# A change to a kernel

A Trainium2 kernel in Tile for eight cores. Each change is traced through the code before it is run; then its result is given, and at the end why.

## The inputs

From the reference program:

~~~python
D_MODEL = 1024
BATCH = 1
SEQ = 512
DEPTH = 1
EPS = 1e-6
SGU_CHUNK = 128
SGU_GROUPS = 8
SGU_WIDTH = D_MODEL
SGU_GROUP_DIM = SGU_WIDTH // SGU_GROUPS
GLA_HEADS = 4
GLA_DK = D_MODEL // 2
GLA_DV = D_MODEL
GLA_HEAD_DK = GLA_DK // GLA_HEADS
GLA_HEAD_DV = GLA_DV // GLA_HEADS
GLA_LOWRANK = 16
GLA_GATE_NORMALIZER = 16.0
GLA_CHUNK = 64
D_FF = -(-(8 * D_MODEL) // (3 * 256)) * 256
IN_SIZES = (SGU_WIDTH, SGU_WIDTH, GLA_DK, GLA_DK, GLA_DV, GLA_DV, GLA_LOWRANK, D_MODEL, D_MODEL)
IN_COLS = 2 * SGU_WIDTH + 2 * GLA_DK + 2 * GLA_DV + GLA_LOWRANK + 2 * D_MODEL
kernel_name = "hybrid_gmlp_gla_gated_merge"
_drawn_inputs = setup_float32
def setup_float32(seed: int = 0) -> dict:
    key = jax.random.key(0)
    ks = jax.random.split(key, 24)
    L = DEPTH
    nrm = jax.random.normal
    def dense(k, fan_in, fan_out):
        return nrm(k, (L, fan_in, fan_out), jnp.float32) * fan_in ** -0.5
    def gain(k, d):
        return 1.0 + 0.05 * nrm(k, (L, d), jnp.float32)
    return {
        "x": nrm(ks[0], (BATCH, SEQ, D_MODEL), jnp.float32),
        "norm1_w": gain(ks[1], D_MODEL),
        "w_in": dense(ks[2], D_MODEL, IN_COLS),
        "b_in": 0.02 * nrm(ks[3], (L, IN_COLS), jnp.float32),
        "sgu_ln_w": gain(ks[4], SGU_WIDTH),
        "sgu_ln_b": 0.02 * nrm(ks[5], (L, SGU_WIDTH), jnp.float32),
        "sgu_w": 0.5 * SGU_CHUNK ** -0.5 * nrm(ks[6], (L, SGU_GROUPS, SGU_CHUNK, SGU_CHUNK), jnp.float32),
        "sgu_b": 1.0 + 0.1 * nrm(ks[7], (L, SGU_GROUPS, SGU_CHUNK), jnp.float32),
        "w_gk2": dense(ks[8], GLA_LOWRANK, GLA_DK),
        "b_gk": 0.1 * nrm(ks[9], (L, GLA_DK), jnp.float32),
        "gla_norm_w": gain(ks[10], GLA_HEAD_DV),
        "w_branch_a": dense(ks[11], SGU_WIDTH, D_MODEL),
        "w_branch_b": dense(ks[12], GLA_DV, D_MODEL),
        "w_out": dense(ks[13], D_MODEL, D_MODEL),
        "norm2_w": gain(ks[14], D_MODEL),
        "w_ffn_gate": dense(ks[15], D_MODEL, D_FF),
        "w_ffn_up": dense(ks[16], D_MODEL, D_FF),
        "w_ffn_down": dense(ks[17], D_FF, D_MODEL),
        "final_norm_w": 1.0 + 0.05 * nrm(ks[18], (D_MODEL,), jnp.float32),
    }
def setup_float32(seed=0):
    import zlib
    import numpy as np
    out = dict(_drawn_inputs(seed))
    spreads = {}
    factors = {'b_in': 3.514,
     'sgu_ln_w': 8.0,
     'sgu_ln_b': 38.011,
     'b_gk': 4.032,
     'gla_norm_w': 3.379,
     'sgu_b': 2.785,
     'norm2_w': 2.834}
    for name, (base, spread) in spreads.items():
        noise = np.random.default_rng([zlib.crc32(name.encode()), seed]).standard_normal(out[name].shape)
        drawn = base * np.exp(spread * noise) if base else spread * noise
        out[name] = __import__('jax').numpy.asarray(drawn.astype(out[name].dtype))
    for name, factor in factors.items():
        out[name] = (out[name] * factor).astype(out[name].dtype)
    return out
def setup_inputs():
    return {k: jnp.asarray(v).astype(jnp.bfloat16) for k, v in setup_float32(0).items()}
~~~

## The kernel

This version passes the check below. Parts that the changes do not touch are left out, as marked.

~~~python
import numpy as np
import ml_dtypes
import concourse.bass as bass
from concourse import mybir
BF = mybir.dt.bfloat16
F32 = mybir.dt.float32
U8 = mybir.dt.uint8
AF = mybir.ActivationFunctionType
ALU = mybir.AluOpType
AX = mybir.AxisListType
ALL = ("core_a", "core_b", "hbm")
EPS = 1e-6
# ... lines 13 to 18 stand in the diff
        "sgu_b": (None, ALL, None),
        "w_gk2": (None, None, ("core_a", "core_b")),
        "b_gk": (None, ("core_a", "core_b")),
        "gla_norm_w": (None, "hbm"),
        "w_branch_a": (None, None, ALL),
        "w_branch_b": (None, None, ALL),
        "w_out": (None, None, ALL),
        "norm2_w": (None, ALL),
        "w_ffn_gate": (None, None, ALL),
        "w_ffn_up": (None, None, ALL),
        "w_ffn_down": (None, None, ALL),
        "final_norm_w": (ALL,),
    }
def _table(nc):
# ... lines 33 to 36 left out
    cols = np.concatenate([low, np.ones_like(low), 1 - low, np.zeros_like(low)], axis=1)
    bf = np.concatenate([caus - low, cols], axis=1).astype(ml_dtypes.bfloat16)
    raw = np.concatenate([np.ascontiguousarray(bf).view(np.uint8), caus.astype(np.uint8)], axis=1)
    return nc.inline_tensor(np.ascontiguousarray(raw), name="tab"), bf.shape[1]
def kernel(tc, ins, outs):
    nc = tc.nc
    out = outs[0]
    tab_d, nbf = _table(nc)
    x = ins["x"][0]
    w_in = ins["w_in"][0]
    b_in = ins["b_in"]
    pe, act, dve, g, sp = nc.tensor, nc.scalar, nc.vector, nc.gpsimd, nc.sync
    with (
        tc.sbuf_pool(name="sb", bufs=1) as sb,
        tc.psum_pool(name="ps", bufs=8) as pp,
    ):
        def ps(shape=(128, 512), dtype=F32):
# ... lines 54 to 59 stand in the diff
        yb_all = [sbt([128, 8, 256], BF, f"yb_all{i}") for i in range(2)]
        mg_all = [sbt([128, 8, 256], BF, f"mg_all{i}") for i in range(2)]
        h_all = [sbt([128, 8, 256], BF, f"h_all{i}") for i in range(2)]
        hs_all = [sbt([128, 8, 2], F32, f"hs_all{i}") for i in range(2)]
# ... lines 64 to 71 stand in the diff
        ):
            nsem = [0]
            def send(dst, src, sem=None, pat="R p f -> S p R f", **kw):
                if sem is None:
                    sem = cc.sems[nsem[0]]
                    nsem[0] += 1
                return sem, cc.remote_dma_broadcast_einops(dst, src, remote_sem=sem, repeat=pat, **kw)
            def gather(dst, src):
                sem, inc = send(dst, src)
                cc.wait_inc(sem, inc, acquire=[dst])
            def gather2(dst, src, acc, part):
                if part[0] is None:
                    part[0] = send(dst, src)
                else:
                    sem, inc = part[0]
# ... lines 87 to 92 stand in the diff
            dve.memset(one16[:], 1.0)
            wz = sbt([128, 512], BF, "wz")
            dve.memset(wz[:], 0.0)
            mhalf = sbt([128, 4], F32, "mhalf")
            dve.memset(mhalf[:], -0.5)
# ... lines 98 to 129 stand in the diff
            def win(dst, off, n=128):
                sp.dma_start(dst, w_in[:, bass.ds(off, n)].rearrange("(k p) c -> p k c", p=128))
            win(wv[:, :, 0:128], own + V0)
            sp.dma_start(wv[:, :, 128:144], w_in[:, GL0:GL0 + 16].rearrange("(k p) c -> p k c", p=128))
            sp.dma_start(wgk2[0:16, :], ins["w_gk2"][0])
            sp.dma_start(wgk2[16:17, :], ins["b_gk"][:, :])
            sp.dma_start(vrow[0:1, 0:128], b_in[:, bass.ds(own + V0, 128)])
            sp.dma_start(vrow[0:1, 128:144], b_in[:, GL0:GL0 + 16])
# ... lines 138 to 178 stand in the diff
            wdv = ins["w_ffn_down"][0].rearrange("(r f) c -> f r c", r=8)
            def late_loads(j):
                fence(acs[0, j][:])
                if j == 0:
                    sp.dma_start(wd[:], wdv[0:256].rearrange("(p j) r c -> p r j c", j=2))
                else:
                    sp.dma_start(wd2[:].rearrange("p s c -> p (s c)"), wdv[256:352].rearrange("(p s) r c -> r p (s c)", p=16))
                    sp.dma_start(wf[:], ins["final_norm_w"].rearrange("(o c) -> o c", o=1).broadcast_to([128, 128]))
            bfv = tab[:, 0:2 * nbf].bitcast(BF)
            tri, cols = bfv[:, 0:128], bfv[:, 128:131]
            mask = tab[:, 2 * nbf:2 * nbf + 128]
            warm = ps()
            def dummy(n):
# ... lines 192 to 324 stand in the diff
            dve.tensor_copy(bco[:], pbc[:, 0:13])
            bhalf = sbt([128, 13], F32, "bhalf")
            dve.tensor_scalar(bhalf[:], pbc[:, 0:13], 0.5, None, ALU.mult)
            nwh = sbt([128, 1], F32, "nwh")
            dve.tensor_scalar(nwh[:], pbc[:, 9:10], 8.0, None, ALU.mult)
            cln = sbt([128, 1], F32, "cln")
            dve.tensor_scalar(cln[:], pbc[:, 11:12], 32.0, None, ALU.mult)
            CU, CR, CGA, CGB, CQ, CK, CN2, CLN, CLB = 0, 4, 5, 6, 7, 8, 10, 11, 12
            kb = sbt([128, 512], BF, "kb")
            qb = sbt([128, 512], BF, "qb")
# ... lines 335 to 349 stand in the diff
            eb = sbt([128, 512], BF, "eb")
            enb = sbt([128, 512], BF, "enb")
            es = sbt([128, 4, 3], F32, "es")
            pctf = pct[:].rearrange("p t c -> p (t c)")
            H = (slice(0, 256), slice(256, 512))
            act.activation(es[:], pcs[:, :, 0:3], AF.Exp, scale=-1.0 / 16)
            act.activation(enb[:, H[0]], pctf[:, H[0]], AF.Exp, scale=1.0 / 16)
            act.activation(eb[:, H[0]], pctf[:, H[0]], AF.Exp, scale=-1.0 / 16)
            act.activation(enb[:, H[1]], pctf[:, H[1]], AF.Exp, scale=1.0 / 16)
            act.activation(eb[:, H[1]], pctf[:, H[1]], AF.Exp, scale=-1.0 / 16)
            act.activation(dsp[:], one16[:, 0:1], AF.Gelu_apprx_tanh)
            kdec = sbt([128, 512], BF, "kdec")
# ... lines 362 to 371 stand in the diff
            pke = [None]
            pvg = [None] * 2
# ... lines 374 to 383 stand in the diff
                    sl = slice((2 * i + t2) * 128, (2 * i + t2) * 128 + 128)
                    pe.matmul(psc[:, t2, :], lhsT=kdec[:, sl], rhs=qdec[:, sl], start=True, stop=True)
                return psc
            def scev(i, psc):
                dve.copy_predicated(sc[:, 2 * i:2 * i + 2, :], mask.unsqueeze(1).broadcast_to([128, 2, 128]), psc[:])
            def ketr(t):
                pe.transpose(pke[0][:, t, :], kdec[:, t * 128:(t + 1) * 128], ident)
            pU = [None] * 3
            def umm(n):
                pU[n] = ps((128, 128))
                pe.matmul(pU[n][:], lhsT=keT[:, n, :], rhs=vg[:, n, :], start=True, stop=True)
# ... lines 395 to 403 left out
            def uhalf(i, ks=range(8)):
                if ks[0] == 0:
                    pu[i] = ps((128, 256))
                colmaj(pu[i], wu, i, ks)
                if ks[-1] == 7:
                    act.activation(gu[:, H[i]], pu[i][:], AF.Gelu_apprx_tanh, bias=bco[:, CU:CU + 1])
            smm = sbt([128, 8], F32, "smm")
            mu = sbt([128, 4], F32, "mu")
            m2 = sbt([128, 4], F32, "m2")
            var = sbt([128, 4], F32, "var")
# ... lines 414 to 420 stand in the diff
            decay(1)
            prow = ps((128, 128))
            pe.matmul(prow[:], lhsT=ones[:], rhs=wT[:], start=True, stop=True)
            btile = sbt([128, 128], F32, "btile")
            dve.scalar_tensor_tensor(btile[:], prow[:], bco[:, CLB:CLB + 1], bsgb[:], ALU.mult, ALU.add)
            vgmm(0)
# ... lines 427 to 461 stand in the diff
            ssr = [sbt([128, 2], F32, f"ssr{i}") for i in range(2)]
            def omat(i):
                po[i] = ps((128, 256))
                for t2 in range(2):
                    t = 2 * i + t2
                    pe.matmul(po[i][:, t2 * 128:t2 * 128 + 128], lhsT=vg[:, t, :], rhs=sc[:, t, :], start=True, stop=(t == 0))
                    if t:
                        pe.matmul(po[i][:, t2 * 128:t2 * 128 + 128], lhsT=sm[:, t - 1, :], rhs=qdec[:, t * 128:t * 128 + 128], start=False, stop=True)
                act.activation(osq[:, H[i]], po[i][:], AF.Square)
            def ssqm(i):
                pss = ps((128, 2))
                for t2 in range(2):
                    pe.matmul(pss[:, t2:t2 + 1], lhsT=osq[:, (2 * i + t2) * 128:(2 * i + t2 + 1) * 128], rhs=ones[:, 0:1], start=True, stop=True)
                return pss
            def ssqx(i, pss):
                dve.tensor_copy(ssr[i][:], pss[:])
                gather(ssq_all[i][:], ssr[i][:])
# ... lines 479 to 481 left out
            def rhalf(i, mid=None):
                pr = ps((128, 256))
                colmaj(pr, wr, i, range(0, 4))
                if mid:
                    mid()
                colmaj(pr, wr, i, range(4, 8))
                act.activation(thr[:, H[i]], pr[:], AF.Tanh, bias=bhalf[:, CR:CR + 1], scale=0.5)
                act.activation(rb[:, H[i]], pr[:], AF.Identity, bias=bco[:, CR:CR + 1])
            def srhalf(i):
                dve.scalar_tensor_tensor(sr[:, H[i]], thr[:, H[i]], 1.0, rb[:, H[i]], ALU.add, ALU.mult)
            def ogate(i):
                dve.scalar_tensor_tensor(og[i][:], po[i][:], nwh[:], sr[:, H[i]], ALU.mult, ALU.mult)
            th = {4: sbt([128, 512], BF, "th4"), 5: sbt([128, 512], BF, "th5")}
            def gate(j, w, i):
                c = CGA if j == 4 else CGB
# ... lines 497 to 504 stand in the diff
                s1 = sbt([128, 2], F32, f"sp{i}")
                rp = sbt([128, 2], F32, f"rp{i}")
                one = lambda o: ssq_all[i][:, bass.ds(o, 1), :].rearrange("p o f -> p (o f)")
                dve.scalar_tensor_tensor(s1[:], one(hp), 256 * 128 * EPS, one(hp + 1), ALU.add, ALU.add)
                powneg(rp[:], s1[:], 2)
                return rp
            dgp = {}
            def ybhalf_d(i, rp):
                for t2 in range(2):
                    dgp[i, t2] = sbt([128, 128], BF, f"dgp{i}{t2}")
                    dve.tensor_scalar(dgp[i, t2][:], ident, rp[:, t2:t2 + 1], None, ALU.mult)
            def ybhalf_b(i):
                prs = ps((128, 256))
                for t2 in range(2):
                    pe.matmul(prs[:, t2 * 128:(t2 + 1) * 128], lhsT=ones[:], rhs=dgp[i, t2][:], start=True, stop=True)
                for t2 in range(2):
                    sl = slice(t2 * 128, t2 * 128 + 128)
                    dve.tensor_tensor(yb[2 * i + t2][:], prs[:, sl], og[i][:, sl], ALU.mult)
                    gather(yb_all[i][:, :, sl], yb[2 * i + t2][:])
            def lnorm(t):
                dve.tensor_scalar(ln[:, t, :], gv[:, t, :], mu[:, t:t + 1], rv2[:, t:t + 1], ALU.subtract, ALU.mult)
            ya = [sbt([128, 256], BF, f"ya{i}") for i in range(2)]
            yt = [sbt([128, 2, 128], BF, f"yt{i}") for i in range(2)]
            def mixm(i):
                pm = ps((128, 2, 128))
                for t2 in range(2):
                    pe.matmul(pm[:, t2, :], lhsT=ln[:, 2 * i + t2, :], rhs=wT[:], start=True, stop=True)
                return pm
            def mixe(i, pm):
                dve.scalar_tensor_tensor(yt[i][:], pm[:], cln[:], btile[:].unsqueeze(1).broadcast_to([128, 2, 128]), ALU.mult, ALU.add)
# ... lines 535 to 561 stand in the diff
            ogate(1)
            ybhalf_d(1, r1)
            gate(4, wga, 0)
            gate(5, wgb, 0)
            ybhalf_b(1)
            load_up(0, yb[3][:])
            ma = [None, None]
            def abranch(i):
                p = ps((128, 256))
                for k in range(8):
                    pe.matmul(p[:], lhsT=wa[:, k, :], rhs=ya_all[i][:, k, :], start=(k == 0), stop=(k == 7))
                ma[i] = sbt([128, 256], BF, f"ma{i}")
                dve.scalar_tensor_tensor(ma[i][:], th[4][:, H[i]], 1.0, p[:], ALU.add, ALU.mult)
            pb = [None] * 4
            def bmm(t):
                i, sl = t // 2, slice((t % 2) * 128, (t % 2) * 128 + 128)
                pb[t] = ps((128, 128))
                for k in range(8):
                    pe.matmul(pb[t][:], lhsT=wb[:, k, :], rhs=yb_all[i][:, k, sl], start=(k == 0), stop=(k == 7))
            def bev(t):
                m = sbt([128, 128], BF, f"mb{t}")
                dve.scalar_tensor_tensor(m[:], th[5][:, t * 128:t * 128 + 128], 1.0, pb[t][:], ALU.add, ALU.mult)
                return m
            def merge(t, m):
                i, sl = t // 2, slice((t % 2) * 128, (t % 2) * 128 + 128)
                mg = sbt([128, 128], BF, f"mg{t}")
                dve.tensor_tensor(mg[:], m[:], ma[i][:, sl], ALU.add)
                gather(mg_all[i][:, :, sl], mg[:])
                return mg
            wf32 = sbt([128, 128], BF, "wf32")
            hT = [sbt([128, 256], BF, f"hT{i}") for i in range(2)]
            hsq = [sbt([128, 256], BF, f"hsq{i}") for i in range(2)]
            hx = [[None], [None]]
# ... lines 595 to 608 stand in the diff
                    pe.matmul(pst[:, t2:t2 + 1], lhsT=hsq[i][:, t2 * 128:(t2 + 1) * 128], rhs=ones[:, 0:1], start=True, stop=True)
                hsr = sbt([128, 2], F32, f"hsr{i}")
                dve.tensor_scalar(hsr[:], pst[:], 1.0 / 1024, EPS / 8, ALU.mult, ALU.add)
                gather(hs_all[i][:], hsr[:])
            rh = [sbt([128, 256], F32, f"rh{i}") for i in range(2)]
            hr = [sbt([128, 2], F32, f"hrs{i}") for i in range(2)]
            def hrstd_a(i):
                hsm = sbt([128, 2], F32, f"hsm{i}")
                hrs = hr[i]
                dve.tensor_reduce(hsm[:], hs_all[i][:].rearrange("p r s -> p s r"), AX.X, ALU.add)
                powneg(hrs[:], hsm[:], 2)
                dgs = []
                for t2 in range(2):
                    dgn = sbt([128, 128], BF, f"dgh{i}{t2}")
                    dve.tensor_scalar(dgn[:], ident, hrs[:, t2:t2 + 1], None, ALU.mult)
                    dgs.append(dgn)
                return dgs
            def hrstd_b(i, dgs):
                prh = ps((128, 256))
                for t2 in range(2):
                    pe.matmul(prh[:, t2 * 128:(t2 + 1) * 128], lhsT=ones[:], rhs=dgs[t2][:], start=True, stop=True)
                dve.tensor_copy(rh[i][:], prh[:])
            def ffn_mm(i, j, w, mid=None):
                p = ps((128, 256))
                for k in range(8):
                    if k == 5 and mid:
                        mid()
                    pe.matmul(p[:], lhsT=w[k // 4][:, k % 4, j:256:2], rhs=h_all[i][:, k, :], start=(k == 0), stop=(k == 7))
                return p
            def ftok_mm(i):
                p = [ps((128, 192)) for _ in range(2)]
                for c, w in ((0, wg_), (96, wup)):
                    for t2 in range(2):
                        for k in range(8):
                            pe.matmul(p[t2][:, c:c + 96], lhsT=h_all[i][:, k, t2 * 128:(t2 + 1) * 128], rhs=w[k // 4][:, k % 4, 256:352], start=(k == 0), stop=(k == 7))
                return p
            def ftok_ev(i, p):
                tk = []
                for t2 in range(2):
# ... lines 648 to 662 left out
            def fsend(i, j, src, pat="R p f -> S p R f"):
                sem = asem[i][0][0] if asem[i] and (i == 0 or j != 1) else None
                asem[i].append(send(act_all[i][j][:], src, sem, pat))
                if j == 1:
                    if i == 0:
                        cc.wait_inc(asem[i][0][0], sum(n for _, n in asem[i]), acquire=[a[:] for a in act_all[i]])
                    else:
                        cc.wait_inc(asem[i][0][0], asem[i][0][1] + asem[i][1][1], acquire=[act_all[i][0][:], act_all[i][2][:]])
                        cc.wait_inc(asem[i][2][0], asem[i][2][1], acquire=[act_all[i][1][:]])
# ... lines 672 to 705 left out
            tk = ftok_ev(0, tp)
# ... lines 707 to 720 left out
            tk = ftok_ev(1, tp)
# ... lines 722 to 728 left out
            def downmm(pd, t, c0, c1):
                i, sl = t // 2, slice((t % 2) * 128, (t % 2) * 128 + 128)
# ... lines 731 to 790 left out
~~~

## The check

Each version is built for the chip and then run in the instruction-level simulator with its race detector on. The run must end, and the outputs must be finite and agree with the reference within bounds. A version can fail by a data race, a semaphore race, a deadlock, NaN or inf, wrong values, a read of memory that it has not written, or a refusal by the build. The simulator fills memory that was never written with NaN and refuses most reads of bytes that still belong to an earlier tile. Tile gives a tile its slot at its first write; tiles of one tag take their slots in the order in which the code first writes them, while other ready work may be reordered; a deadlock over slots is found when the kernel is built.

## Change 1, to the kernel above

~~~diff
--- before.py
+++ after.py
@@ -13,6 +13,7 @@
 U0, V0, Q0, K0, VG0, R0, GL0, GA0, GB0 = 0, 1024, 2048, 2560, 3072, 4096, 5120, 5136, 6160
 def input_shard_spec():
     return {
+        "x": (None, ALL, None),
         "sgu_ln_w": (None, ALL),
         "sgu_ln_b": (None, ALL),
         "sgu_w": (None, ALL, None, None),
@@ -54,6 +55,8 @@
             return pp.tile(list(shape), dtype, name="ps")
         def sbt(shape, dtype, name):
             return sb.tile(list(shape), dtype, name=name)
+        xp = [sbt([128, 8, 128], BF, f"xp{c}") for c in range(4)]
+        xT_all = sbt([128, 8, 64], BF, "xT_all")
         stat_all = sbt([128, 8, 8], F32, "stat_all")
         ya_all = [sbt([128, 8, 256], BF, f"ya_all{i}") for i in range(2)]
         ssq_all = [sbt([128, 8, 2], F32, f"ssq_all{i}") for i in range(2)]
@@ -64,8 +67,8 @@
         act_all = [[sbt([128, n, 256], BF, f"act_all{i}{j}") for j, n in enumerate((8, 8, 6))] for i in range(2)]
         fin_all = [sbt([128, 8, 128], BF, f"fin_all{t}") for t in range(4)]
         fss_all = [sbt([128, 8, 2], F32, f"fss_all{t}") for t in range(4)]
-        shared = [stat_all, *ya_all, *ssq_all, *yb_all, *mg_all, *h_all, *hs_all, *act_all[0], *act_all[1], *fin_all, *fss_all]
-        NS = 25
+        shared = [*xp, xT_all, stat_all, *ya_all, *ssq_all, *yb_all, *mg_all, *h_all, *hs_all, *act_all[0], *act_all[1], *fin_all, *fss_all]
+        NS = 30
         with (
             tc.collective(replica_groups=[list(range(8))], shared_outs=[a[:] for a in shared], sems=NS) as cc,
             tc.manual_schedule(),
@@ -87,6 +90,8 @@
                     cc.wait_inc(sem, inc + send(dst, src, sem)[1], acquire=acc)
             def powneg(dst, src, n):
                 g.tensor_tensor(dst, src, mhalf[:, 0:n], ALU.pow)
+            rowA = sbt([128, 128], BF, "rowA")
+            dve.memset(rowA[:], 0.0)
             ones = sbt([128, 128], BF, "ones")
             dve.memset(ones[:], 1.0)
             one16 = sbt([128, 16], F32, "one16")
@@ -98,32 +103,30 @@
             ident = sbt([128, 128], BF, "ident")
             g.affine_select(ident[:], ones[:], [[-1, 128]], ALU.is_equal, 0.0, base=0, channel_multiplier=1)
             ident = ident[:]
-            x_sb = sbt([128, 4, 1024], BF, "x_sb")
+            xo = sbt([64, 1024], BF, "xo")
             tab = sbt([128, 2 * nbf + 128], U8, "tab")
-            rowA = sbt([128, 128], BF, "rowA")
             wgk2 = sbt([128, 128], BF, "wgk2")
             vrow = sbt([128, 144], BF, "vrow")
-            vgrow = sbt([128, 128], BF, "vgrow")
+            vgb = sbt([128, 128], BF, "vgb")
+            onef = sbt([64, 128], F32, "onef")
             rowB = sbt([128, 128], BF, "rowB")
             gl = sbt([128, 4, 128], BF, "gl")
             glT = sbt([128, 4, 128], BF, "glT")
-            for z in (rowA, rowB, vrow, wgk2, vgrow, gl):
+            dve.memset(rowB[:], 0.0)
+            for z in (vrow, wgk2, gl):
                 dve.memset(z[:], 0.0)
+            dve.memset(onef[:], 1.0)
             dve.memset(glT[:], 1.0)
             wsg = sbt([128, 128], BF, "wsg")
             bsgb = sbt([128, 128], BF, "bsgb")
             wv = sbt([128, 8, 144], BF, "wv")
             wkk, wq, wvg, wu, wr, wga, wgb, wa, wb, wo = (
                 sbt([128, 8, 128], BF, n) for n in ("wkk", "wq", "wvg", "wu", "wr", "wga", "wgb", "wa", "wb", "wo"))
+            sp.dma_start(xo[:], x[:, :])
+            act.dma_start(rowA[0:8, :], ins["norm1_w"][0].rearrange("(k p) -> k p", p=128))
             for d, n in ((rowB[9:10, :], "gla_norm_w"), (rowB[10:11, :], "norm2_w"), (rowB[11:12, :], "sgu_ln_w"), (rowB[12:13, :], "sgu_ln_b")):
-                g.dma_start(d, ins[n][:, :])
-            sp.dma_start(x_sb[:, 0, :], x[0:128, :])
-            act.dma_start(rowA[0:8, :], ins["norm1_w"][0].rearrange("(k p) -> k p", p=128))
-            sp.dma_start(x_sb[:, 1, :], x[128:256, :])
-            sp.dma_start(x_sb[:, 2, :], x[256:384, :])
-            sp.dma_start(x_sb[:, 3, :], x[384:512, :])
+                act.dma_start(d, ins[n][:, :])
             dsp = sbt([128, 1], F32, "dsp")
-            act.activation(dsp[:], one16[:, 0:1], AF.Gelu_apprx_tanh)
             pid = sp.partition_id()
             pidv = dve.partition_id()
             own = pid * 128
@@ -138,41 +141,43 @@
             def fence(ap):
                 sp.keepalive_nop([sp.lower_ap(ap)])
             win(wkk[:], (pid // 2) * 128 + K0)
-            win(wq[:], (pid // 2) * 128 + Q0)
             sp.dma_start(rowB[7:9, :], b_in[0, 2048:3072].rearrange("(j c) -> j c", c=512)[:, bass.ds((pid // 2) * 128, 128)])
             sp.dma_start(rowB[0:5, :], b_in[0, 0:5120].rearrange("(j c) -> j c", c=1024)[:, bass.ds(own, 128)])
             sp.dma_start(rowB[5:7, :], b_in[0, 5136:7184].rearrange("(j c) -> j c", c=1024)[:, bass.ds(own, 128)])
-            sp.dma_start(tab[:], tab_d[:, :])
-            win(wvg[:], own + VG0)
-            sp.dma_start(vgrow[0:1, :], b_in[:, bass.ds(own + VG0, 128)])
-            sp.dma_start(wsg[:], ins["sgu_w"][0, 0])
-            sp.dma_start(bsgb[:], ins["sgu_b"][0].broadcast_to([128, 128]))
-            fence(wkk[:])
-            win(wu[:], own + U0)
-            fence(wq[:])
-            win(wr[:], own + R0)
-            fence(wvg[:])
-            win(wga[:], own + GA0)
-            fence(wu[:])
-            win(wgb[:], own + GB0)
-            prev = [wr, wga, wgb]
+            xs = [sbt([128, 2, 64], BF, f"xs{c}") for c in range(4)]
+            def late_win():
+                fence(xs[3][:])
+                win(wq[:], (pid // 2) * 128 + Q0)
+                sp.dma_start(tab[:], tab_d[:, :])
+                win(wvg[:], own + VG0)
+                sp.dma_start(vgb[:], b_in[:, bass.ds(own + VG0, 128)].broadcast_to([128, 128]))
+                sp.dma_start(wsg[:], ins["sgu_w"][0, 0])
+                sp.dma_start(bsgb[:], ins["sgu_b"][0].broadcast_to([128, 128]))
+                fence(wq[:])
+                win(wu[:], own + U0)
+                fence(wvg[:])
+                win(wr[:], own + R0)
+                fence(wu[:])
+                win(wga[:], own + GA0)
+                fence(wr[:])
+                win(wgb[:], own + GB0)
+            prev = [wu, wga, wgb]
             def bulk(dst, src, tile):
                 fence(prev[0][:])
                 sp.dma_start(dst, src)
                 prev.pop(0)
                 prev.append(tile)
-            xc = sbt([128, 4, 128], BF, "xc")
             wd = sbt([128, 8, 2, 128], BF, "wd")
             wd2 = sbt([128, 6, 128], BF, "wd2")
             wg_ = [sbt([128, 4, 352], BF, f"wg{i}") for i in range(2)]
             wup = [sbt([128, 4, 352], BF, f"wup{i}") for i in range(2)]
             wf = sbt([128, 128], BF, "wf")
-            bulk(wa[:], ins["w_branch_a"][0].rearrange("(k p) c -> p k c", p=128), wa)
-            bulk(wb[:], ins["w_branch_b"][0].rearrange("(k p) c -> p k c", p=128), wb)
-            bulk(xc[:], x[:, bass.ds(own, 128)].rearrange("(t p) c -> p t c", p=128), xc)
-            bulk(wo[:], ins["w_out"][0].rearrange("(k p) c -> p k c", p=128), wo)
-            for h_ in range(2):
-                bulk(wg_[h_][:], ins["w_ffn_gate"][0].rearrange("(k p) c -> p k c", p=128)[:, 4 * h_:4 * h_ + 4], wg_[h_])
+            def bulk_all():
+                bulk(wa[:], ins["w_branch_a"][0].rearrange("(k p) c -> p k c", p=128), wa)
+                bulk(wb[:], ins["w_branch_b"][0].rearrange("(k p) c -> p k c", p=128), wb)
+                bulk(wo[:], ins["w_out"][0].rearrange("(k p) c -> p k c", p=128), wo)
+                for h_ in range(2):
+                    bulk(wg_[h_][:], ins["w_ffn_gate"][0].rearrange("(k p) c -> p k c", p=128)[:, 4 * h_:4 * h_ + 4], wg_[h_])
             def load_up(h_, after):
                 fence(after)
                 sp.dma_start(wup[h_][:], ins["w_ffn_up"][0].rearrange("(k p) c -> p k c", p=128)[:, 4 * h_:4 * h_ + 4])
@@ -192,133 +197,105 @@
                 for _ in range(n):
                     pe.matmul(warm[:], lhsT=wz[:, 0:128], rhs=wz[:], start=True, stop=True)
             dummy(5)
-            w1x = sbt([128, 8, 128], BF, "w1x")
-            pw1 = [ps((128, 4, 128)) for _ in range(2)]
-            for hh in range(2):
-                pe.matmul(pw1[hh][:], lhsT=rowA[:], rhs=ident[:, 4 * hh:4 * hh + 4].unsqueeze(2).broadcast_to([128, 4, 128]), start=True, stop=True)
-            xnT = sbt([128, 8, 512], BF, "xnT")
-            ss = sbt([128, 4], F32, "ss")
-            ssb = sbt([128, 4], F32, "ssb")
-            ss2 = sbt([128, 4], F32, "ss2")
-            rs = sbt([128, 4], F32, "rs")
-            junkA = sbt([128, 1024], BF, "junkA")
-            junkD = sbt([128, 1024], BF, "junkD")
-            def sq(t):
-                act.activation(junkA[:], x_sb[:, t, :], AF.Square, accum_out=ss[:, t:t + 1])
-            def sqa(t):
-                act.activation(junkA[:, 0:512], x_sb[:, t, 0:512], AF.Square, accum_out=ss[:, t:t + 1])
-            def sqb(t):
-                dve.scalar_tensor_tensor(junkD[:, 0:512], x_sb[:, t, 512:1024], 1.0, x_sb[:, t, 512:1024], ALU.mult, ALU.mult, accum_out=ssb[:, t:t + 1])
-            def rstd(t, two=False):
-                if two:
-                    g.tensor_scalar(ss2[:, t:t + 1], ss[:, t:t + 1], ssb[:, t:t + 1], 1024 * EPS, ALU.add, ALU.add)
-                else:
-                    g.tensor_scalar(ss2[:, t:t + 1], ss[:, t:t + 1], 1024 * EPS, None, ALU.add)
-                powneg(rs[:, t:t + 1], ss2[:, t:t + 1], 1)
-            def diag(t):
-                xs = sbt([128, 1024], BF, f"xs{t}")
-                dve.tensor_scalar(xs[:], x_sb[:, t, :], rs[:, t:t + 1], 32.0, ALU.mult, ALU.mult)
-                return xs
-            def tmm(t, xs):
-                pt = ps((128, 8, 128), BF)
-                for k in range(8):
-                    pe.transpose(pt[:, k, :], xs[:, k * 128:(k + 1) * 128], ident)
-                return pt
-            def tev(t, pt):
-                dve.tensor_tensor(xnT[:, :, t * 128:t * 128 + 128], pt[:], w1x[:], ALU.mult)
-            def tokmaj(psv, t, w, n, brow):
-                for k in range(8):
-                    pe.matmul(psv, lhsT=xnT[:, k, t * 128:(t + 1) * 128], rhs=w[:, k, :n], start=(k == 0), stop=False)
-                pe.matmul(psv, lhsT=ones[:], rhs=brow, start=False, stop=True)
+            ss = sbt([64, 2], F32, "ss")
+            ss2 = sbt([64, 1], F32, "ss2")
+            rs = sbt([64, 1], F32, "rs")
+            junkA = sbt([64, 512], BF, "junkA")
+            junkD = sbt([128, 512], BF, "junkD")
+            w1T = sbt([128, 8], F32, "w1T")
+            xraw = sbt([128, 8, 64], BF, "xraw")
+            xw1 = sbt([128, 8, 64], F32, "xw1")
+            dg64 = sbt([64, 64], F32, "dg64")
+            act.activation(junkA[:], xo[:, 0:512], AF.Square, accum_out=ss[:, 0:1])
+            dve.scalar_tensor_tensor(junkD[0:64, :], xo[:, 512:1024], 1.0, xo[:, 512:1024], ALU.mult, ALU.mult, accum_out=ss[:, 1:2])
+            g.tensor_scalar(ss2[:], ss[:, 0:1], ss[:, 1:2], 1024 * EPS, ALU.add, ALU.add)
+            g.tensor_tensor(rs[:], ss2[:], mhalf[0:64, 0:1], ALU.pow)
+            pw1 = ps((128, 128), BF)
+            pe.transpose(pw1[:], rowA[:], ident)
+            ptx = ps((128, 8, 64), BF)
+            for k in range(8):
+                pe.transpose(ptx[:, k, :], xo[:, k * 128:(k + 1) * 128], ident[0:64, 0:64])
+            dve.tensor_copy(w1T[:], pw1[:, 0:8])
+            dve.tensor_tensor(xw1[:], ptx[:], w1T[:].unsqueeze(2).broadcast_to([128, 8, 64]), ALU.mult)
+            act.activation(xraw[:], ptx[:], AF.Copy)
+            act.activation(dsp[:], one16[:, 0:1], AF.Softplus)
+            dummy(2)
+            dve.tensor_scalar(dg64[:], ident[0:64, 0:64], rs[:], 32.0, ALU.mult, ALU.mult)
+            prb = ps((128, 64))
+            pe.matmul(prb[:], lhsT=onef[:], rhs=dg64[:], start=True, stop=True)
+            for c in range(4):
+                dve.tensor_tensor(xs[c][:], xw1[:, 2 * c:2 * c + 2, :], prb[:].unsqueeze(1).broadcast_to([128, 2, 64]), ALU.mult)
+                gather(xp[c][:], xs[c][:].rearrange("p k t -> p (k t)"))
+            dummy(4)
+            late_win()
+            bulk_all()
+            xsem = cc.sems[nsem[0]]
+            nsem[0] += 1
+            cc.wait_inc(xsem, cc.remote_dma_broadcast_einops(xT_all[:], xraw[:], remote_sem=xsem, rearrange="R p S t -> S p R t"), acquire=[xT_all[:]])
+            def X(k, r0, r1):
+                return xp[k // 2][:, r0:r1, (k % 2) * 64:(k % 2) * 64 + 64]
+            def tokmaj(psv, t, w, n, ks):
+                for k in ks:
+                    pe.matmul(psv, lhsT=X(k, 2 * t, 2 * t + 2), rhs=w[:, k, :n], start=(k == 0), stop=False)
             def colmaj(pst, w, i, ks=range(8)):
                 for k in ks:
-                    pe.matmul(pst[:, 0:256], lhsT=w[:, k, :], rhs=xnT[:, k, i * 256:i * 256 + 256], start=(k == 0), stop=(k == 7))
-            pv = [None] * 4
-            def vtile(t):
-                pv[t] = ps((128, 144))
-                tokmaj(pv[t][:], t, wv, 144, vrow[:])
-            def vget(t):
-                dve.tensor_copy(gl[:, t, 0:16], pv[t][:, 128:144])
-            pgl = [None]
-            pz = [None]
-            def glt(t):
-                if t == 0:
-                    pgl[0] = ps((128, 4, 128), BF)
-                pe.transpose(pgl[0][:, t, :], gl[:, t, :], ident)
-                dve.tensor_copy(glT[0:16, t, :], pgl[0][0:16, t, :])
-            def zt(t):
-                if t == 0:
-                    pz[0] = ps((128, 4, 128))
-                pe.matmul(pz[0][:, t, :], lhsT=glT[:, t, :], rhs=wgk2[:], start=True, stop=True)
+                    pe.matmul(pst[:, 0:256].rearrange("p (r t) -> p r t", t=64), lhsT=w[:, k, :], rhs=X(k, 4 * i, 4 * i + 4), start=(k == 0), stop=(k == 7))
+            pv = [ps((128, 2, 144)) for _ in range(2)]
+            pk = [ps((128, 256)) for _ in range(2)]
+            vsb = sbt([128, 4, 128], F32, "vsb")
             gv = sbt([128, 4, 128], BF, "gv")
             st = sbt([128, 2, 4], F32, "st")
-            jv = sbt([128, 128], BF, "jv")
             wsm = sbt([128, 128], BF, "wsm")
             wT = sbt([128, 128], BF, "wT")
             sc = sbt([128, 4, 128], BF, "sc")
+            def vpiece(c):
+                for t in range(4):
+                    tokmaj(pv[t // 2][:, t % 2, :], t, wv, 144, (2 * c, 2 * c + 1))
+            def vbias(t):
+                pe.matmul(pv[t // 2][:, t % 2, :], lhsT=ones[:], rhs=vrow[:], start=False, stop=True)
+            def kpiece(c, i):
+                colmaj(pk[i], wkk, i, (2 * c, 2 * c + 1))
+            def vget(h):
+                dve.tensor_copy(gl[:, 2 * h:2 * h + 2, 0:16], pv[h][:, :, 128:144])
+                act.activation(vsb[:, 2 * h:2 * h + 2, :], pv[h][:, :, 0:128], AF.Copy)
             def gelv(t):
-                act.activation(gv[:, t, :], pv[t][:, 0:128], AF.Gelu_apprx_tanh, accum_out=st[:, 0, t:t + 1])
+                act.activation(gv[:, t, :], vsb[:, t, :], AF.Gelu_apprx_tanh, accum_out=st[:, 0, t:t + 1])
             def gsq(t):
-                act.activation(jv[:], gv[:, t, :], AF.Square, accum_out=st[:, 1, t:t + 1])
-            sqa(0)
-            sqb(0)
-            rstd(0, True)
-            sq(1)
-            for hh in range(2):
-                dve.tensor_copy(w1x[:, 4 * hh:4 * hh + 4, :], pw1[hh][:])
-            rstd(1)
-            d0 = diag(0)
-            dummy(3)
-            p0 = tmm(0, d0)
-            sq(2)
-            rstd(2)
-            d1 = diag(1)
-            tev(0, p0)
-            p1 = tmm(1, d1)
-            dummy(2)
-            sq(3)
-            rstd(3)
-            d2 = diag(2)
-            p2 = tmm(2, d2)
-            tev(1, p1)
-            d3 = diag(3)
-            vtile(0)
-            tev(2, p2)
-            vget(0)
-            gelv(0)
-            p3 = tmm(3, d3)
-            vtile(1)
-            tev(3, p3)
-            vget(1)
-            gelv(1)
-            gsq(0)
-            gsq(1)
+                dve.scalar_tensor_tensor(junkD[:, 0:128], gv[:, t, :], 1.0, gv[:, t, :], ALU.mult, ALU.mult, accum_out=st[:, 1, t:t + 1])
             g.memset(sc[:], 0.0)
             g.affine_select(wsm[:], wsg[:], [[-1, 128]], ALU.is_ge, 0.0, base=0, channel_multiplier=1)
+            vpiece(0)
+            kpiece(0, 0)
+            vpiece(1)
+            kpiece(0, 1)
+            vpiece(2)
+            kpiece(1, 0)
+            vpiece(3)
+            vbias(0)
+            vbias(1)
+            vget(0)
+            vbias(2)
+            vbias(3)
+            vget(1)
+            kpiece(1, 1)
+            pgl = ps((128, 4, 128), BF)
+            pz = [ps((128, 2, 128)) for _ in range(2)]
+            spl = sbt([128, 4, 128], BF, "spl")
+            def glt(h):
+                for t in (2 * h, 2 * h + 1):
+                    pe.transpose(pgl[:, t, :], gl[:, t, :], ident)
+                dve.tensor_copy(glT[0:16, 2 * h:2 * h + 2, :], pgl[0:16, 2 * h:2 * h + 2, :])
+            def zt(h):
+                for t2 in range(2):
+                    pe.matmul(pz[h][:, t2, :], lhsT=glT[:, 2 * h + t2, :], rhs=wgk2[:], start=True, stop=True)
+                act.activation(spl[:, 2 * h:2 * h + 2, :], pz[h][:], AF.Softplus, scale=-1.0)
             glt(0)
-            vtile(2)
+            kpiece(2, 0)
             glt(1)
+            kpiece(2, 1)
             zt(0)
-            vget(2)
-            gelv(2)
-            vtile(3)
-            vget(3)
-            gelv(3)
-            act.activation(dsp[:], one16[:, 0:1], AF.Softplus)
-            pk = [ps((128, 256)), None]
-            glt(2)
+            kpiece(3, 0)
             zt(1)
-            colmaj(pk[0], wkk, 0, range(0, 3))
-            glt(3)
-            zt(2)
-            colmaj(pk[0], wkk, 0, range(3, 6))
-            zt(3)
-            colmaj(pk[0], wkk, 0, range(6, 8))
-            for t in (2, 3):
-                dve.scalar_tensor_tensor(junkD[:, 0:128], gv[:, t, :], 1.0, gv[:, t, :], ALU.mult, ALU.mult, accum_out=st[:, 1, t:t + 1])
-            gather(stat_all[:], st[:].rearrange("p a b -> p (a b)"))
-            spl = sbt([128, 4, 128], BF, "spl")
-            act.activation(spl[:], pz[0][:], AF.Softplus, scale=-1.0)
             pbc = ps((128, 128), BF)
             pe.transpose(pbc[:], rowB[:], ident)
             bco = sbt([128, 13], F32, "bco")
@@ -335,15 +312,26 @@
             def kbev(i):
                 dve.tensor_scalar(kb[:, i * 256:i * 256 + 256], pk[i][:], bco[:, CK:CK + 1], None, ALU.add)
             kbev(0)
-            pk[1] = ps((128, 256))
-            colmaj(pk[1], wkk, 1, range(0, 6))
+            kpiece(3, 1)
+            kbev(1)
             pct = ps((128, 4, 128))
             pcs = ps((128, 4, 4))
-            for t in range(4):
-                pe.matmul(pct[:, t, :], lhsT=spl[:, t, :], rhs=tri, start=True, stop=True)
-                pe.matmul(pcs[:, t, 0:3], lhsT=spl[:, t, :], rhs=cols, start=True, stop=True)
-            colmaj(pk[1], wkk, 1, range(6, 8))
-            kbev(1)
+            pq = [None] * 2
+            def qhalf(i, ks=range(8)):
+                if ks[0] == 0:
+                    pq[i] = ps((128, 256))
+                colmaj(pq[i], wq, i, ks)
+                if ks[-1] == 7:
+                    dve.tensor_scalar(qb[:, i * 256:i * 256 + 256], pq[i][:], bco[:, CQ:CQ + 1], None, ALU.add)
+            def cumsum(h):
+                for t in (2 * h, 2 * h + 1):
+                    pe.matmul(pct[:, t, :], lhsT=spl[:, t, :], rhs=tri, start=True, stop=True)
+                    pe.matmul(pcs[:, t, 0:3], lhsT=spl[:, t, :], rhs=cols, start=True, stop=True)
+            qhalf(0, range(0, 3))
+            cumsum(0)
+            qhalf(0, range(3, 5))
+            cumsum(1)
+            qhalf(0, range(5, 8))
             pwt = ps((128, 128), BF)
             pe.transpose(pwt[:], wsm[:], ident)
             dve.tensor_copy(wT[:], pwt[:])
@@ -362,10 +350,6 @@
             qdec = sbt([128, 512], BF, "qdec")
             vg = sbt([128, 4, 128], BF, "vg")
             keT = sbt([128, 3, 128], BF, "keT")
-            def qhalf(i):
-                pq = ps((128, 256))
-                colmaj(pq, wq, i)
-                dve.tensor_scalar(qb[:, H[i]], pq[:], bco[:, CQ:CQ + 1], None, ALU.add)
             def decay(i):
                 dve.tensor_tensor(kdec[:, H[i]], kb[:, H[i]], enb[:, H[i]], ALU.mult)
                 dve.tensor_tensor(qdec[:, H[i]], qb[:, H[i]], eb[:, H[i]], ALU.mult)
@@ -374,10 +358,11 @@
             def vgmm(t):
                 if t % 2 == 0:
                     pvg[t // 2] = ps((128, 2, 128))
-                tokmaj(pvg[t // 2][:, t % 2, :], t, wvg, 128, vgrow[:])
+                for k in range(8):
+                    pe.matmul(pvg[t // 2][:, t % 2, :], lhsT=X(k, 2 * t, 2 * t + 2), rhs=wvg[:, k, :], start=(k == 0), stop=(k == 7))
             def vgev(ts):
                 a = ts[0] % 2
-                act.activation(vg[:, ts[0]:ts[-1] + 1, :], pvg[ts[0] // 2][:, a:a + len(ts), :], AF.Copy)
+                dve.tensor_tensor(vg[:, ts[0]:ts[-1] + 1, :], pvg[ts[0] // 2][:, a:a + len(ts), :], vgb[:].unsqueeze(1).broadcast_to([128, len(ts), 128]), ALU.add)
             def scmm(i):
                 psc = ps((128, 2, 128))
                 for t2 in range(2):
@@ -414,7 +399,6 @@
             rv = sbt([128, 4], F32, "rv")
             rv2 = sbt([128, 4], F32, "rv2")
             ln = sbt([128, 4, 128], BF, "ln")
-            qhalf(0)
             dve.tensor_scalar(ec[:], es[:, 1, 0:2], E(0, 2), None, ALU.mult)
             decay(0)
             qhalf(1)
@@ -427,35 +411,35 @@
             vgmm(1)
             vgev((0, 1))
             sc0 = scmm(0)
-            dve.tensor_reduce(smm[:], stat_all[:].rearrange("p r s -> p s r"), AX.X, ALU.add)
             pke[0] = ps((128, 3, 128), BF)
             ketr(0)
             ketr(1)
             act.activation(keT[:, 0:2, :], pke[0][:, 0:2, :], AF.Copy)
-            dve.tensor_tensor(m2[:], smm[:, 0:4], smm[:, 0:4], ALU.mult)
             scev(0, sc0)
             vgmm(2)
             vgev((2,))
             sc1 = scmm(1)
             ketr(2)
-            dve.scalar_tensor_tensor(var[:], m2[:], -1.0 / 1024, smm[:, 4:8], ALU.mult, ALU.add)
-            dve.tensor_scalar(mu[:], smm[:, 0:4], 1.0 / 1024, None, ALU.mult)
             act.activation(keT[:, 2, :], pke[0][:, 2, :], AF.Copy)
             scev(1, sc1)
-            dve.tensor_scalar(rv[:], var[:], 0.0, 1024 * EPS, ALU.max, ALU.add)
-            g.tensor_tensor(rv2[:], rv[:], mhalf[:], ALU.pow)
+            vgmm(3)
+            vgev((3,))
+            for t in range(4):
+                gelv(t)
+                gsq(t)
+            gather(stat_all[:], st[:].rearrange("p a b -> p (a b)"))
+            uhalf(0, range(0, 4))
             umm(0)
             act.activation(sm[:, 0, :], pU[0][:], AF.Copy, scale=ec[:, 0:1])
             umm(1)
             act.activation(T1[:], pU[1][:], AF.Copy, scale=E(1, 2))
-            vgmm(3)
             umm(2)
             dve.scalar_tensor_tensor(S1[:], pU[0][:], ec[:, 1:2], T1[:], ALU.mult, ALU.add)
             act.activation(T2[:], pU[2][:], AF.Copy, scale=E(2, 2))
-            vgev((3,))
             dve.scalar_tensor_tensor(S2[:], S1[:], E(2, 1), T2[:], ALU.mult, ALU.add)
             dve.tensor_scalar(sm[:, 1, :], S1[:], E(2, 0), None, ALU.mult)
             dve.tensor_scalar(sm[:, 2, :], S2[:], E(3, 0), None, ALU.mult)
+            uhalf(0, range(4, 8))
             po = [None] * 2
             osq = sbt([128, 512], BF, "osq")
             og = [sbt([128, 256], BF, f"og{i}") for i in range(2)]
@@ -497,8 +481,9 @@
                 pg = ps((128, 256))
                 colmaj(pg, w, i)
                 act.activation(th[j][:, H[i]], pg[:], AF.Tanh, bias=bhalf[:, c:c + 1], scale=0.5)
-            id2 = sbt([128, 128], BF, "id2")
-            g.tensor_scalar(id2[:], ident, 2.0, None, ALU.mult)
+            xT = xT_all[:].rearrange("p r t -> p (r t)")
+            xw = sbt([128, 512], BF, "xw")
+            g.tensor_scalar(xw[:], xT, bco[:, CN2:CN2 + 1], None, ALU.mult)
             hp = (pidv // 2) * 2
             yb = [sbt([128, 128], BF, f"yb{t}") for t in range(4)]
             def ybhalf_a(i):
@@ -535,27 +520,32 @@
                 dve.tensor_tensor(ya[i][:], yt[i][:].rearrange("p a b -> p (a b)"), gu[:, H[i]], ALU.mult)
                 gather(ya_all[i][:], ya[i][:])
             omat(0)
-            uhalf(0, range(0, 6))
+            rhalf(0)
             ss0 = ssqm(0)
             ssqx(0, ss0)
-            uhalf(0, range(6, 8))
+            omat(1)
+            dve.tensor_reduce(smm[:], stat_all[:].rearrange("p r s -> p s r"), AX.X, ALU.add)
+            dve.tensor_tensor(m2[:], smm[:, 0:4], smm[:, 0:4], ALU.mult)
+            dve.scalar_tensor_tensor(var[:], m2[:], -1.0 / 1024, smm[:, 4:8], ALU.mult, ALU.add)
+            dve.tensor_scalar(mu[:], smm[:, 0:4], 1.0 / 1024, None, ALU.mult)
+            dve.tensor_scalar(rv[:], var[:], 0.0, 1024 * EPS, ALU.max, ALU.add)
+            g.tensor_tensor(rv2[:], rv[:], mhalf[:], ALU.pow)
+            srhalf(0)
+            ogate(0)
+            uhalf(1)
+            ss1 = ssqm(1)
+            ssqx(1, ss1)
             lnorm(0)
             lnorm(1)
-            m0 = {}
-            rhalf(0, lambda: m0.update(m=mixm(0)))
-            mixe(0, m0["m"])
+            r0 = ybhalf_a(0)
             lnorm(2)
             lnorm(3)
-            omat(1)
-            r0 = ybhalf_a(0)
-            srhalf(0)
-            uhalf(1)
-            ogate(0)
-            ss1 = ssqm(1)
-            ssqx(1, ss1)
+            rhalf(1)
+            m0 = mixm(0)
+            mixe(0, m0)
             ybhalf_d(0, r0)
             m1 = mixm(1)
-            rhalf(1, lambda: ybhalf_b(0))
+            ybhalf_b(0)
             mixe(1, m1)
             r1 = ybhalf_a(1)
             srhalf(1)
@@ -595,14 +585,14 @@
             def wout(t):
                 i, sl = t // 2, slice((t % 2) * 128, (t % 2) * 128 + 128)
                 phh = ps((128, 128))
-                pe.matmul(phh[:], lhsT=xc[:, t, :], rhs=id2[:], start=True, stop=False)
                 for k in range(8):
-                    pe.matmul(phh[:], lhsT=wo[:, k, :], rhs=mg_all[i][:, k, sl], start=False, stop=(k == 7))
+                    pe.matmul(phh[:], lhsT=wo[:, k, :], rhs=mg_all[i][:, k, sl], start=(k == 0), stop=(k == 7))
                 hw = sbt([128, 128], BF, f"hw{t}")
-                dve.tensor_scalar(hw[:], phh[:], bhalf[:, CN2:CN2 + 1], None, ALU.mult)
+                tk = slice(t * 128, t * 128 + 128)
+                dve.scalar_tensor_tensor(hw[:], phh[:], bhalf[:, CN2:CN2 + 1], xw[:, tk], ALU.mult, ALU.add)
+                dve.scalar_tensor_tensor(hT[i][:, sl], phh[:], 0.5, xT[:, tk], ALU.mult, ALU.add)
                 gather2(h_all[i][:, :, sl], hw[:], [h_all[i][:]], hx[i])
-                act.activation(hsq[i][:, sl], phh[:], AF.Square, scale=0.5)
-                act.activation(hT[i][:, sl], phh[:], AF.Copy, scale=0.5)
+                act.activation(hsq[i][:, sl], hT[i][:, sl], AF.Square)
             def hsum(i):
                 pst = ps((128, 2))
                 for t2 in range(2):
~~~

### Trace

1. Hunks in order.
 - Spec: `x` is sharded on its sequence axis, so a core sees [64, 1024].
 - Buffers: new shared `xp[0..3]` [128,8,128] and `xT_all` [128,8,64]; `NS` goes 25 to 30.
 - `rowA` moves up. `x_sb` becomes `xo` [64,1024]. `vgb` replaces `vgrow`; `onef` is new.
 - Loads: later windows move into `late_win`, bulk loads into `bulk_all`; `xc` goes.
 - Front end: the local norm, transposes, `prb`, four gathers and one all-to-all replace `xnT`. `X`, `tokmaj` and `colmaj` are rewritten. `pv` becomes two tiles (128,2,144), `pk` two (128,256), `pz` two (128,2,128).
 - `qhalf` takes a k range; `cumsum` is split.
 - `vgev` adds `vgb`; the LN statistics move later, and so does the `stat_all` gather.
 - `xw` replaces `id2`; `wout` adds the residual on the Vector engine. Half 0 and half 1 calls are reordered.

2. Semaphores and shared buffers. `gather(xp[c][:], ...)` takes four entries of `cc.sems`, and `xsem = cc.sems[nsem[0]]` with `nsem[0] += 1` a fifth. 25 + 5 = 30 = `NS`, and the shared list gains exactly five tiles. Each new wait has its own semaphore. The sends of `xs[c]` carry [128, 128] per rank into `xp[c]` [128, 8, 128]: the sizes agree.

3. Does the all-to-all deliver the right residual? `xraw[:, S, :]` holds feature chunk S of this core's 64 tokens. The pattern `"R p S t -> S p R t"` sends chunk S to core S, at index R of the sender. `xT` is then [128 own features, 512 tokens], which is what `wout` slices by `tk`. Formerly `id2` put 2x into `phh` and the result was halved; now 0.5·`phh` + x gives the same h, and `xw` carries the norm weight. The value is right.

4. Norm front end. `ss[:, 0:1]` comes from the `AF.Square` over columns 0..511, `ss[:, 1:2]` from the Vector instruction over 512..1023. `ss2` adds both and 1024·EPS; the power is -0.5, and `dg64` multiplies by 32. `onef` [64,128] ones times diagonal [64,64] gives `prb` [128,64] with each token's scale on every partition. `xw1` has one PSUM input, `ptx`; the `xs[c]` instruction also has one, `prb`. The Trainium skill's PSUM page allows at most one tensor input from PSUM, so both are legal. `ptx` in BF is 8·64·2 = 1024 bytes, inside one bank. `rowA` is memset whole before its transpose, so no unwritten byte is read.

5. Slots of the PSUM tag, eight of them. First writes run `warm`, `pw1`, `ptx`, `prb`, `pv[0]`, `pv[1]`, `pk[0]`, `pk[1]`: eight. The ninth is `pgl`, which can take the slot of `pw1`, whose last reader `dve.tensor_copy(w1T[:], pw1[:, 0:8])` does not depend on `pgl`. `pz[0]` and `pz[1]` follow `ptx` and `prb`, both read before the gathers. `pbc`, `pq[0]`, `pct` and `pcs` come later, after the readers of `pv` in `vget` and while `kbev` releases `pk`. No cycle shows.

6. `vpiece`, by hand. The tile is `pv = [ps((128, 2, 144)) for _ in range(2)]`: 288 fp32, 1152 bytes, one bank each, with t = 0 and t = 1 sharing `pv[0]`. The loop is `for t in range(4): tokmaj(pv[t // 2][:, t % 2, :], t, wv, 144, (2 * c, 2 * c + 1))`, and the matmul has `start=(k == 0), stop=False`.
 First trip, c = 0:
 - t=0, k=0, start: clears the bits of the bank, writes columns 0..143 and sets their bits.
 - t=0, k=1: adds. Columns 0..143 hold k0+k1.
 - t=1, k=0, start: same bank, all four quadrants.
 - t=1, k=1: adds on columns 144..287.
 The question is what that third instruction does to columns 0..143.

7. The PSUM page says a matmul that opens a group clears the written-bits over the whole 2 KiB bank in the quadrants it writes, whichever columns it names, leaving the data. So after t=1, k=0, columns 0..143 keep k0+k1 but their bits are clear; only 144..287 have theirs set.
 Middle trip, c = 1: t=0, k=2 has start False and finds the bits clear. It overwrites columns 0..143 with the k2 product alone and sets the bits. k=3 then adds. t=1, k=2 finds its bits set and adds properly.
 Last trip, c = 3: t=0 adds k6 and k7. `vbias(0)` adds the bias. Final t=0 is k2..k7 + bias; the k0 and k1 products are gone. t=1 is complete. By the same steps in `pv[1]`, t=2 loses k0 and k1, and t=3 is complete.

8. Could an order on the queue save it? The skill's TensorE page says matmuls start and complete in program order, and `vpiece(0)` finishes all four t before `vpiece(1)` begins. The `kpiece` calls between them write other banks. The loss happens every time, on all cores.

9. Does the loss reach an output? `vget` copies the columns 128..143 of `pv` to `gl` and columns 0..127 to `vsb`. The first feeds the decay gate through `glT` and Softplus; the second feeds `gelv`, the LN statistics, `ln` and `ya`. For tokens 0..127 and 256..383 a quarter of the 1024-feature contraction is missing. With `sgu_ln_w` scaled by 8, the normalised v is far off in those tokens, and so is branch A. All values remain finite: the dropped sum is replaced by another finite one.

10. The same pattern elsewhere. `kpiece` interleaves i = 0 and 1, but `pk[0]` and `pk[1]` are separate banks. `vgmm(0)` runs all eight k before `vgmm(1)` opens in the shared tile, so nothing is lost there. `pct` and `pcs` use one-instruction groups. `qhalf` interleaves with `cumsum` in other banks. Only `vpiece` has two groups open in one bank.

11. Remaining places. `xs[3]` is written before `late_win` fences on it, and `prev = [wu, wga, wgb]` names tiles loaded inside `late_win`, which runs before `bulk_all`. `vgb` is broadcast to 128 partitions and added once per token, as the row matmul did. `gsq` now uses `junkD[:, 0:128]` on one engine with `accum_out` in F32. The `stat_all` reduction follows its gather. `xw` is a GpSimd instruction with SBUF operands only. Readers of removed tiles in left-out lines cannot be judged.

12. Weighing. No race, cycle or illegal operand came up in the printed lines. The cleared bits in `pv` are certain on every schedule and raise no error, so the run should end with finite outputs that differ from the reference. Forecast: wrong values.

Verdict before the run: it gives wrong values (chance of passing: 4 in 100).

### Result

The version was refused by the build.

~~~text
AssertionError: matmul: the stationary operand (lhsT) lowers to [[1024, 128], [128, 2], [1, 64]], which must be a [K, M] pattern with exactly one free dimension (got 3 dims including the partition dim); slice or rearrange lhsT so its free dims merge (the compiler back end: "RHS AP can only have one free dimension")
~~~

## Trying a fix

The message refuses an lhsT that lowers to `[[1024, 128], [128, 2], [1, 64]]`. `X(k, r0, r1)` cuts `xp[k // 2][:, r0:r1, (k % 2) * 64:(k % 2) * 64 + 64]` from a row of 8·128 = 1024 elements. One rank's 64 tokens are contiguous, but the next rank starts 128 on, because its slot holds two feature chunks. Two ranks therefore cannot merge into 128 columns. The change's `tokmaj` and `vgmm` both pass this as the stationary operand. This repair puts one chunk's eight rank blocks side by side, so the rank step becomes 64. Storing `xp[c]` as 16 blocks, chunk first, cures both readers at the source; two sends per piece share one semaphore through `gather2`, as `wout` already does. Separately, steps 6 and 7 found `vpiece` clearing the open group in its bank: only t even may start.

~~~diff
--- before.py
+++ after.py
@@ -56,5 +56,5 @@
         def sbt(shape, dtype, name):
             return sb.tile(list(shape), dtype, name=name)
-        xp = [sbt([128, 8, 128], BF, f"xp{c}") for c in range(4)]
+        xp = [sbt([128, 16, 64], BF, f"xp{c}") for c in range(4)]
         xT_all = sbt([128, 8, 64], BF, "xT_all")
         stat_all = sbt([128, 8, 8], F32, "stat_all")
@@ -226,5 +226,7 @@
             for c in range(4):
                 dve.tensor_tensor(xs[c][:], xw1[:, 2 * c:2 * c + 2, :], prb[:].unsqueeze(1).broadcast_to([128, 2, 64]), ALU.mult)
-                gather(xp[c][:], xs[c][:].rearrange("p k t -> p (k t)"))
+                xpart = [None]
+                for j in range(2):
+                    gather2(xp[c][:, 8 * j:8 * j + 8, :], xs[c][:, j, :], [xp[c][:]], xpart)
             dummy(4)
             late_win()
@@ -234,11 +236,12 @@
             cc.wait_inc(xsem, cc.remote_dma_broadcast_einops(xT_all[:], xraw[:], remote_sem=xsem, rearrange="R p S t -> S p R t"), acquire=[xT_all[:]])
             def X(k, r0, r1):
-                return xp[k // 2][:, r0:r1, (k % 2) * 64:(k % 2) * 64 + 64]
+                b = (k % 2) * 8
+                return xp[k // 2][:, b + r0:b + r1, :].rearrange("p r t -> p (r t)")
             def tokmaj(psv, t, w, n, ks):
                 for k in ks:
-                    pe.matmul(psv, lhsT=X(k, 2 * t, 2 * t + 2), rhs=w[:, k, :n], start=(k == 0), stop=False)
+                    pe.matmul(psv, lhsT=X(k, 2 * t, 2 * t + 2), rhs=w[:, k, :n], start=(k == 0 and t % 2 == 0), stop=False)
             def colmaj(pst, w, i, ks=range(8)):
                 for k in ks:
-                    pe.matmul(pst[:, 0:256].rearrange("p (r t) -> p r t", t=64), lhsT=w[:, k, :], rhs=X(k, 4 * i, 4 * i + 4), start=(k == 0), stop=(k == 7))
+                    pe.matmul(pst[:, 0:256], lhsT=w[:, k, :], rhs=X(k, 4 * i, 4 * i + 4), start=(k == 0), stop=(k == 7))
             pv = [ps((128, 2, 144)) for _ in range(2)]
             pk = [ps((128, 256)) for _ in range(2)]
~~~

Two rank blocks now span 128 contiguous elements, so every `X` has one free dimension. `xp` keeps its 1024 elements per partition and the semaphore total stays 30, since both sends of a piece share one. In each `pv` bank only the even t clears the bits; the odd t's first product finds them clear and overwrites. The new risk is the order of those two starts and the doubled sends. Another fault hidden behind the refusal, perhaps over PSUM slots, weighs more. Chance of passing: 70 in 100.

The patched version stopped with an error in the simulator.

~~~text
concourse.bass_interp.WorkerFailure: Worker process crashed during simulation: 1 (exit code 1), 2 (exit code 1), 3 (exit code 1), 5 (exit code 1), 8 (exit code 1)
Worker 1 raised RuntimeError: I-346: start=False matmul into ps_295 outside an open accumulation group in that PSUM bank (none started, already stopped, or the data belongs to another group): missing start=True?
(The other workers' errors are in this exception's `raised`, and on stderr.)
~~~

### A second try, on top of the first

The first try's `lhsT` repair took: the kernel now builds and reaches the simulator. Its PSUM repair fell short. Worker 1 reports instruction I-346, a matmul with start=False into `ps_295`, outside an open group in that bank. In the printed lines only `pv` fits. The first try made `start=(k == 0 and t % 2 == 0)`, so the odd t never starts a group of its own in the bank that it shares. `vbias(0)` also gives stop=True before `vbias(1)` writes the same bank with start=False. The message does not say which of the two it met. Restoring the odd start would bring back the loss of steps 6 and 7, so two interleaved groups need two banks. Four `pv` tiles give each t its own start and stop; `vbias` and `vget` must follow.

~~~diff
--- before.py
+++ after.py
@@ -240,9 +240,9 @@
             def tokmaj(psv, t, w, n, ks):
                 for k in ks:
-                    pe.matmul(psv, lhsT=X(k, 2 * t, 2 * t + 2), rhs=w[:, k, :n], start=(k == 0 and t % 2 == 0), stop=False)
+                    pe.matmul(psv, lhsT=X(k, 2 * t, 2 * t + 2), rhs=w[:, k, :n], start=(k == 0), stop=False)
             def colmaj(pst, w, i, ks=range(8)):
                 for k in ks:
                     pe.matmul(pst[:, 0:256], lhsT=w[:, k, :], rhs=X(k, 4 * i, 4 * i + 4), start=(k == 0), stop=(k == 7))
-            pv = [ps((128, 2, 144)) for _ in range(2)]
+            pv = [ps((128, 144)) for _ in range(4)]
             pk = [ps((128, 256)) for _ in range(2)]
             vsb = sbt([128, 4, 128], F32, "vsb")
@@ -254,12 +254,13 @@
             def vpiece(c):
                 for t in range(4):
-                    tokmaj(pv[t // 2][:, t % 2, :], t, wv, 144, (2 * c, 2 * c + 1))
+                    tokmaj(pv[t][:], t, wv, 144, (2 * c, 2 * c + 1))
             def vbias(t):
-                pe.matmul(pv[t // 2][:, t % 2, :], lhsT=ones[:], rhs=vrow[:], start=False, stop=True)
+                pe.matmul(pv[t][:], lhsT=ones[:], rhs=vrow[:], start=False, stop=True)
             def kpiece(c, i):
                 colmaj(pk[i], wkk, i, (2 * c, 2 * c + 1))
             def vget(h):
-                dve.tensor_copy(gl[:, 2 * h:2 * h + 2, 0:16], pv[h][:, :, 128:144])
-                act.activation(vsb[:, 2 * h:2 * h + 2, :], pv[h][:, :, 0:128], AF.Copy)
+                for t in (2 * h, 2 * h + 1):
+                    dve.tensor_copy(gl[:, t, 0:16], pv[t][:, 128:144])
+                    act.activation(vsb[:, t, :], pv[t][:, 0:128], AF.Copy)
             def gelv(t):
                 act.activation(gv[:, t, :], vsb[:, t, :], AF.Gelu_apprx_tanh, accum_out=st[:, 0, t:t + 1])
~~~

Each t now opens, adds to and closes a group in a bank of its own, which satisfies the simulator's rule and keeps the k0 and k1 products. The tag holds four `pv`, two `pk` and `pgl`: seven, once `warm`, `pw1`, `ptx` and `prb` are done. `pz[0]` takes the eighth and `pz[1]` follows `vget(0)`, whose readers need nothing later, so no slot cycle appears. The remaining risk is a later fault in the reordered second half or the new sends. Chance of passing: 77 in 100.

The patched version passed the check.

The patched version passes, so the refusal is cured and nothing later fails in the simulator; it was not run on a chip. The patch costs one more send per piece, since each of the four now takes two, and two more PSUM slots for `pv`. "so two interleaved groups need two banks" is false: by the written-bits, one group per bank would do, opened by the even t's k = 0 and stopped only at the odd t's `vbias`.

## Why change 1 failed

The rule that decides the refusal is the build's own: `lhsT` must be a [K, M] pattern with one free dimension. The replaced `tokmaj` kept to it by reading `xnT[:, k, t * 128:(t + 1) * 128]`, one contiguous run of 128.

The second fault lies in `pv`. By the Trainium skill's PSUM page, the first matmul of a group clears the written-bits of the whole bank in the quadrants it writes, so the version as changed loses the k = 0 and k = 1 products of the even t. Before the change, `vtile` took a `ps((128, 144))` for each t and ran all eight k into it.

The first try cured that loss but left `stop=True` in `vbias(0)`. The simulator then counts the bank's group as stopped, and `vbias(1)` adds to it with start=False. By the PSUM page the last flag has no observable effect in hardware, so there only the checker objects. Four tiles, each with its own start and stop, satisfy both rules.

On a chip. The build refuses this version, so no program exists and nothing reaches a chip.

The trace in hindsight. No step took the stationary operand's shape. Step 1 says "`X`, `tokmaj` and `colmaj` are rewritten"; step 6 quotes `tokmaj` only for its flags, and step 10 clears `vgmm` without lowering `lhsT=X(k, 2 * t, 2 * t + 2)`. Step 12's "No race, cycle or illegal operand came up" therefore rested on an unchecked operand. That `colmaj` reshapes its output to "p (r t) -> p r t" already showed that `X` had two free dims.

Step 5 is also wrong that `prb` is read before the gathers: the `tensor_tensor` calls for `xs[1]` to `xs[3]` read it after `gather(xp[0][:], ...)` in the same loop. This has no part in the refusal.

The loss traced in steps 6 and 7 follows the PSUM page's rule, but the build stopped first, so no run showed its wrong values. Step 12's "raise no error, so the run should end" does not hold for the simulator: the change already had `vbias(0)` with stop=True before `vbias(1)` with start=False in one bank, the pair that stopped the first try, so past the build the check would have ended in that error at the latest. The patched version does not have it: each t has a bank of its own, and no start clears another t's bits.

To carry over. When a change re-lays out a tile that a matmul takes as `lhsT`, write the sliced operand as [step, count] pairs and check that the free dims merge into one: the outer step must equal the inner step times the inner count. When sums share a PSUM bank, follow both flags through the whole loop: a start clears the bank's bits in the quadrants it writes, and for the simulator a stop closes the group, so that a later start=False matmul there can be refused, as in the first try.
